# A change to a kernel

A Trainium2 kernel in raw Bass. Each change is traced through the code before it is run; then its result is given, and at the end why.

## The inputs

From the reference program:

~~~python
D_MODEL = 1024
BATCH = 1
SEQ = 512
DEPTH = 2
CHUNK = 64
N_MIXERS = 2
POOL_WINDOWS = (2, 4, 8, 16)
N_POOL_GROUPS = len(POOL_WINDOWS)
POOL_GROUP_DIM = D_MODEL // N_POOL_GROUPS
CONV_WIDTH = 3
D_FF = ((8 * D_MODEL // 3 + 255) // 256) * 256
N_SUB = 3
N_MOD = 3
RMS_EPS = 1e-6
N_POOL_LAYERS = (DEPTH + 1) // 2
N_CONV_LAYERS = DEPTH // 2
DEPTH_2 = 1
D_MIX = D_MODEL
SB_HEADS = 8
SB_HEAD_DIM = 64
D_SB = SB_HEADS * SB_HEAD_DIM
D_RG = D_MIX - D_SB
RG_BLOCKS = 8
RG_BLOCK_DIM = D_RG // RG_BLOCKS
CONV_WIDTH_2 = 4
RG_C = 8.0
D_IN_PROJ = 3 * D_SB + 2 * D_RG
Q_BLOCK = 128
PEER_HEADS = 8
PEER_N_KEYS = 128
PEER_N_EXPERTS = PEER_N_KEYS * PEER_N_KEYS
PEER_D_KEY = 256
PEER_HALF = PEER_D_KEY // 2
PEER_TOPK = 16
TOKEN_CHUNK = 128
EPS = 1e-6
_drawn_inputs = setup_inputs
def setup_inputs(seed=0):
    out = dict(first_inputs(seed))
    for name, value in second_inputs(seed + 1).items():
        if name != "x":
            out[name + "_2"] = value
    return out
def setup_inputs(seed=0):
    import zlib
    import numpy as np
    out = dict(_drawn_inputs(seed))
    spreads = {}
    factors = {'q_norm_2': 5.19,
     'k_norm_2': 5.398,
     'rg_b_a_2': 32.041,
     'rg_b_x_2': 8.0,
     'out_norm_sb_2': 9.241,
     'out_norm_rg_2': 9.088,
     'norm_ffn_2': 9.897}
    for name, (base, spread) in spreads.items():
        noise = np.random.default_rng([zlib.crc32(name.encode()), seed]).standard_normal(out[name].shape)
        drawn = base * np.exp(spread * noise) if base else spread * noise
        out[name] = __import__('jax').numpy.asarray(drawn.astype(out[name].dtype))
    for name, factor in factors.items():
        out[name] = (out[name] * factor).astype(out[name].dtype)
    return out
~~~

## The kernel

This version passes the check below. Parts that the changes do not touch are left out, as marked.

~~~python
import concourse.bass as bass
from concourse import mybir
import numpy as np
F32 = mybir.dt.float32
F32R = mybir.dt.float32r
BF16 = mybir.dt.bfloat16
U32 = mybir.dt.uint32
ALU = mybir.AluOpType
ACT = mybir.ActivationFunctionType
AXX = mybir.AxisListType.X
P = 128
T = 512
# ... lines 13 to 18 left out
LOOK = 3
SEG = {}
_at = 0
for _name, _n in (("ffn0_in", 2 * FT), ("ffn0_out", FT), ("pool", 2),
                  ("ffn1_in", 2 * FT), ("ffn1_out", FT),
                  ("ffn2_in", 2 * FT), ("ffn2_out", FT),
                  ("conv_in", 24), ("conv_out", 8),
                  ("ffn3_in", 2 * FT), ("ffn3_out", FT),
                  ("qk", 8), ("xr", 4), ("gr", 4), ("gates", 1), ("v", 4), ("mix_out", 8),
                  ("query", 16), ("up", 128), ("down", 128)):
    SEG[_name] = (_at, _n)
    _at += _n
NORM_TILES = (8, 8, 8, 8, 8, 8, 8, 8, 0, 0, 8)
ALL_NORMS = (0, 1, 2, 3, 4, 5, 6, 7, 10)
SQ_NORMS = (0, 1, 2, 3, 4, 5, 6, 10)
SPLIT_NORMS = (0, 2, 3, 4, 5, 7, 10)
XS_NORMS = (1, 2, 3, 4, 5, 7, 8, 10)
DEFERRED = (2, 3, 4, 5, 7, 8, 10)
OUT_ORDER = (4, 5, 6, 7, 0, 1, 2, 3)
OUT_AT = {1: 4, 3: 5, 5: 6, 7: 7, 12: 0, 17: 1}
LAG = 4
Z_BANK = (2, 3, 0, 1, 6)
V_BANK = (0, 1, 6, 7)
ZN = len(Z_BANK)
MEAN_COPY_AT = 10
RG_BANK = (2, 3, 6, 5)
SB_BANK = (0, 1, 4, 7)
DECAY_STEPS = 21
CORNER = {4: 0, 8: 4, 16: 12}
BAND = P + 16
N_GROUPS = _at
SMALL = {}
_at = 0
for _name, _n in (("ada_b", 18 * KT), ("norm_g", 6 * KT), ("pool_scale", KT),
                  ("conv_w", 3 * KT), ("final_g", KT), ("zero", KT), ("eps", 1), ("eps_sq", 1)):
    SMALL[_name] = _at
    _at += _n
N_SMALL = _at
SMALL2 = {}
_at = 0
for _name, _n in (("norm_mix", KT), ("q_gain", 1), ("k_gain", 1), ("conv_w2", 16), ("conv_b2", 4),
                  ("b_a", 4), ("b_x", 4), ("lam", 4), ("out_gain", KT), ("norm_ffn", KT),
                  ("zero2", KT), ("eps2", 1)):
    SMALL2[_name] = _at
    _at += _n
N_SMALL2 = _at
HEADS = 8
QK_BANK = (4, 5, 2, 3, 4, 5, 0, 1)
XR_BANK = (2, 3, 4, 5)
QUERY_BANK = (4, 5, 0, 1)
GR_BANK = (0, 1, 6, 7)
CT = 4
N_PLAIN = 5
BLK, MASK, MEAN_H, IDENT, IOTA = range(N_PLAIN)
TRI, ONES, IDENT_R, FAR = range(4)
AB_COLS = 768
AB_OFF = {1: (0, 384), 3: (384, 512), 2: (512, 768)}
PH = 8
HP = 2 * PH
NK = 128
TOP = 16
# ... lines 80 to 85 stand in the diff
TD = DT * P
LEADS = (16, 8, 8, 8)
GAPS = (16, 16, 8)
LEAD_AT = [sum(LEADS[:tt]) for tt in range(TT + 1)]
CHUNK_AT = [LEAD_AT[TT] + CHUNKS * j + sum(GAPS[:j]) for j in range(DT)]
assert CHUNK_AT[-1] + CHUNKS + GAPS[-1] == NK and all(n % 4 == 0 for n in LEADS + GAPS + (CHUNKS,))
PICKS = PH * TOP
PAIRS = ((0, 1, 16), (1, 4, 8), (4, 16, 4))
PAIR_AT = (0, 16, 40, 88)
NPAIR = PAIR_AT[-1]
RING = 4
LOWEST = -3.0e38
PIECE = 16
PIECES = NK // PIECE
UNITS = []
for _h in range(0, HEADS, 2):
    UNITS += [("outer", ((_h, 1, 0), (_h, 3, 384))), ("outer", ((_h + 1, 1, 0), (_h + 1, 3, 384))),
              ("middle", ((_h, 2, 0), (_h + 1, 2, 256))),
              ("whole", ((_h, 0, 0),)), ("whole", ((_h + 1, 0, 0),))]
PAIR = 5
LAST_OF_HEAD = {_h: PAIR * (_h // 2) + 3 + _h % 2 for _h in range(HEADS)}
TAKE_AT = {LAST_OF_HEAD[_h] + LAG + 2: _h for _h in range(HEADS)}
def lows_for(u):
    return PAIR * (u // PAIR) + max(u % PAIR, 2) + 1
def at(c, i, m):
    return c if i is None else i * m + c
def tiles_before(norms, n):
    return sum(NORM_TILES[m] for m in norms if m < n)
def scaled_before(n):
    return KT * XS_NORMS.index(n)
def build(nc, stream, ada, c_rows, smalls, consts, bands_in, smalls2, consts2, keys, u_rows, xin, out):
    KB = 1024
    def place(name, kib, shape, dt):
        return nc.alloc_sbuf_tensor_at(name, shape, dt, offset=base + int(kib * KB))
    base = (nc.sbuf_base + 63) // 64 * 64
    raw = place("raw", 0, [P, R, GB, P], F32)
    whi = place("whi", 16, [P, R, GB, P], F32R)
    wlo = place("wlo", 32, [P, R, GB, P], F32R)
    x = place("x", 48, [P, KT, T], F32)
    hhi = place("hhi", 64, [P, KT, T], F32R)
    hlo = place("hlo", 80, [P, KT, T], F32R)
    small = place("small", 96, [P, N_SMALL], F32)
    mod = place("mod", 97.25, [P, 18 * KT], F32)
    coef = place("coef", 97.875, [P, 2, 6 * KT], F32)
    ada_dot = place("ada_dot", 98.5, [P, KT], F32)
    one_col = place("one_col", 98.625, [P, 1], F32)
    corner_lo = place("corner_lo", 98.75, [P, 32], F32R)
    tok_std = place("tok_std", 98.9375, [P, 2 * TT], F32)
    tok_rstd = place("tok_rstd", 98.96875, [P, 2 * TT], F32)
    mean_d = place("mean_d", 99, [P, P], F32)
    uhi = place("uhi", 99.5, [P, FT, T], F32R)
    ulo = place("ulo", 143.5, [P, FT, T], F32R)
    silu = place("silu", 187.5, [P, 2, T], F32)
    u32 = place("u32", 191.5, [P, 2, T], F32)
    ada_raw = place("ada_raw", 195.5, [P, 2, D], F32)
    cond_row = place("cond_row", 203.5, [P, D], F32)
    first_raw = place("first_raw", 123.5, [P, KT, 2, D], F32)
# ... lines 143 to 197 left out
    r_gate = place("r_gate", 188.25, [P, CT, T], F32)
    i_gate = place("i_gate", 140, [P, CT, T], F32)
    a_dec = place("a_dec", 148, [P, CT, T], F32)
    tanh_a = place("tanh_a", 156, [P, CT, T], F32)
    qn = place("qn", 132, [P, 2, T], F32)
    cx = place("cx", 136, [P, 2, T], F32)
    sp = place("sp", 164, [P, 2, T], F32)
    ab_hi = [place(f"ab_hi{a}", at_kb, [P, 2, AB_COLS], F32R) for a, at_kb in enumerate((80, 88))]
    ab_lo = [place(f"ab_lo{a}", at_kb, [P, 2, AB_COLS], F32R) for a, at_kb in enumerate((168, 174))]
    whole_hi = place("whole_hi", 180, [P, 2, T], F32R)
    whole_lo = place("whole_lo", 184, [P, 2, T], F32R)
    w32 = place("w32", 188, [P, 2, T], F32)
    w_hi = place("w_hi", 192, [P, 2, T], F32R)
    w_lo = place("w_lo", 196, [P, 2, T], F32R)
    round_raw = place("round_raw", 195.5, [P, 4 * P], F32)
    small2 = place("small2", 202.5, [P, N_SMALL2], F32)
    decay = place("decay", 203, [P, 8, CT], F32)
    sq_plain = place("sq_plain", 203.25, [P, N_PLAIN, P], F32)
    sq_round = place("sq_round", 205.75, [P, 4, P], F32R)
    key32 = place("key32", 140, [P, HP, NK], F32)
    qt32 = place("qt32", 148, [P, 2, T], F32)
    top_v = place("top_v", 156, [P, PH, 2, TT, TOP], F32)
    top_i = place("top_i", 160, [P, PH, 2, TT, TOP], U32)
    top_b = place("top_b", 112, [P, PH, 2, TT, TOP], BF16)
    rest1 = place("rest1", 178, [P, TT, NK], F32)
    cand = place("cand", 122, [P, PH, NPAIR], F32)
    rest2 = place("rest2", 130, [P, PH, NPAIR], F32)
    is_pos = place("is_pos", 138, [P, PH, TOP, TOP], BF16)
    prod = place("prod", 142, [P, PH, TOP, TOP], BF16)
    best_v = place("best_v", 190, [P, PH, TOP], F32)
    best_p = place("best_p", 190.5, [P, PH, TOP], U32)
    pos_u = place("pos_u", 191, [P, 2, PH, TOP], U32)
    pos_f = place("pos_f", 125, [P, 2, PH, TOP], F32)
    row_step = place("row_step", 160, [P, PH, TT, TOP], BF16)
    row_at = place("row_at", 161, [P, TOP], BF16)
    pos_b = place("pos_b", 192, [P, 2, PH, TOP], BF16)
    below = place("below", 192.5, [P, PH, TOP], F32)
    expo = place("expo", 193, [P, PH, TOP], F32)
    esum = place("esum", 193.5, [P, 2, PH], F32)
    chosen = place("chosen", 194, [P, 3, PH * TOP], F32)
    iota_b = place("iota_b", 202, [P, P], BF16)
    hot_n = place("hot_n", 177, [P, 2, TC, P], F32)
    hot_m = place("hot_m", 185, [P, 2, TC, P], BF16)
    hot_w = place("hot_w", 189, [P, 2, TC, P], F32)
    pick = place("pick", 197, [P, 2, TD], BF16)
    pick_w = place("pick_w", 198.5, [P, TD], F32)
    row_v = place("row_v", 195.5, [P, PICKS], F32)
    gain0 = place("gain0", 200, [P, PICKS], F32)
    act_w = place("act_w", 200.5, [P, PICKS], F32)
    cell_u = place("cell_u", 201, [P, PICKS], U32)
    cell_v = place("cell_v", 201.5, [P, PICKS], U32)
    h_row = place("h_row", 172, [P, D], F32)
    dots = place("dots", 176, [P, PICKS], F32)
    gel = place("gel", 176.5, [P, PICKS], F32)
    ring = place("ring", 48, [P, RING, D], F32)
    spread = place("spread", 100, [P, NK, P], F32)
    g_ring = place("g_ring", 177, [P, 4, TD - P], F32)
    act_out = place("act_out", 164, [P, 4, TD], F32)
    act_in = place("act_in", 181, [P, 4, TD], F32)
    we32 = place("we32", 187, [P, 2, TD], F32)
    we = [place(f"we{s}", at_kb, [P, 2, TD], F32R) for s, at_kb in enumerate((190, 193, 196, 172))]
    x_back = place("x_back", 64, [P, KT, T], F32)
    y = place("y", 80, [P, TT, D], F32)
    expert_weights = nc.dram_tensor("expert_weights", (DT - 1, P, NK, P), F32).ap()
    expert_acts = nc.dram_tensor("expert_acts", (NK, P, TD), F32).ap()
    x_kept = nc.dram_tensor("x_kept", (P, KT, T), F32).ap()
    v_rows = stream.rearrange("c p g n -> (c p) (g n)")
    psum = [nc.alloc_psum_tensor(f"bank{b}", [P, T], F32) for b in range(8)]
    sems = {}
    def sem(name):
        if name not in sems:
            sems[name] = nc.alloc_semaphore(name)
        return sems[name]
    const_landed = sem("const_landed")
    raw_landed = [sem(f"raw_landed{s}") for s in range(R)]
    hi_ready = sem("hi_ready")
    lo_ready = sem("lo_ready")
    pe_groups = sem("pe_groups")
    x_ready = sem("x_ready")
    sq_ready = sem("sq_ready")
    sq_used = sem("sq_used")
    ms_ready = sem("ms_ready")
    std_ready = sem("std_ready")
    rstd_ready = sem("rstd_ready")
    xs_hi_ready = sem("xs_hi_ready")
    xs_ready = sem("xs_ready")
    shift_hi_ready = sem("shift_hi_ready")
    shifts_ready = sem("shifts_ready")
    shift_turned = sem("shift_turned")
    pair_scaled = sem("pair_scaled")
    pool_banks = sem("pool_banks")
    out_sq_ready = sem("out_sq_ready")
    out_sq_used = sem("out_sq_used")
    out_std_ready = sem("out_std_ready")
    mix_step = sem("mix_step")
    xn_ready = sem("xn_ready")
    hhi_ready = sem("hhi_ready")
    h_ready = sem("h_ready")
    silu_ready = sem("silu_ready")
    u_mul = sem("u_mul")
    uhi_ready = sem("uhi_ready")
    u_ready = sem("u_ready")
    cond_ready = sem("cond_ready")
    setup_done = sem("setup_done")
    cond_landed = sem("cond_landed")
    ada_landed = [sem(f"ada_landed{s}") for s in range(2)]
    first_landed = [sem(f"first_landed{k}") for k in range(KT)]
    ada_used = sem("ada_used")
    mod_ready = sem("mod_ready")
    coef_ready = sem("coef_ready")
    gate_ready = sem("gate_ready")
    bank_done = sem("bank_done")
    bands_hi = sem("bands_hi")
    wide_copied = sem("wide_copied")
    pool_z = sem("pool_z")
    pool_hi = sem("pool_hi")
    pool_ready = sem("pool_ready")
    pool_mixed = sem("pool_mixed")
    cgate_ready = sem("cgate_ready")
    cu_ready = sem("cu_ready")
    cv_step = sem("cv_step")
# ... lines 319 to 376 left out
    acts_stored = [sem(f"acts_stored{s}") for s in range(4)]
# ... lines 378 to 384 left out
    x_landed = sem("x_landed")
# ... lines 386 to 390 left out
    ring_used = sem("ring_used")
    gel_ready = sem("gel_ready")
# ... lines 393 to 416 left out
    assert FT == BODY * BODIES + 2 and ADA_AT[0] + BODIES == LATE and ADA_AT[1] + BODIES == ADA_AT[2] and ADA_AT[2] + BODIES == 18
    SUB_NORM = {0: 0, 1: 2, 2: 3, 3: 5}
    n_groups = N_GROUPS
    with nc.Block() as block:
        @block.sync
        def _(sp):
# ... lines 423 to 435 left out
            with sp.Fori(0, n) as i:
# ... lines 437 to 440 left out
            sp.wait_ge(ring_used, 2 * PICKS)
# ... lines 442 to 448 left out
        def _(pool):
# ... lines 450 to 454 left out
            def lo_range(first, last):
                n = (last - first) // R
                with pool.Fori(0, n) as i:
# ... lines 458 to 471 left out
            def gather(q):
                rows, cell = (u_rows, cell_u) if q < PICKS else (v_rows, cell_v)
                if q >= RING:
                    pool.wait_ge(ring_used, q - RING + 1)
                c = q % PICKS
# ... lines 477 to 480 left out
            for q in range(2 * PICKS):
                gather(q)
        @block.scalar
        def _(act):
# ... lines 485 to 529 left out
            def ffn(q):
# ... lines 531 to 553 left out
                with act.Fori(0, BODIES - 1) as i:
# ... lines 555 to 568 left out
                for half in range(2):
# ... lines 570 to 580 left out
                    with act.Fori(0, 2) as i:
# ... lines 582 to 698 left out
            for c in range(CT):
# ... lines 700 to 703 left out
                act.activation(gelu_out[:, c, :], psum[GR_BANK[c]][:, :], ACT.Gelu_apprx_tanh).then_inc(gelu_ready, 1)
# ... lines 705 to 783 left out
            act.dma_start(x_kept, x[:, :, :]).then_inc(x_stored, 16)
# ... lines 785 to 800 left out
            def store_acts(m, i):
                act.wait_ge(gelu_done, at(m + 1, i, 4))
                dst = expert_acts[m] if i is None else expert_acts[bass.ds(i * 4 + m, 1)].rearrange("a n t -> (a n) t")
                act.dma_start(dst, act_out[:, m % 4, :]).then_inc(acts_stored[m % 4], 16)
            def column(m, i, first=True):
# ... lines 806 to 808 left out
                if m >= 4:
                    act.wait_ge(acts_stored[m % 4], at(16 * (m // 4), i, 16))
                act.activation(act_out[:, m % 4, :], psum[4 + m % 4][:, 0:TD], ACT.Gelu_apprx_tanh).then_inc(gelu_done, 1)
                if m:
                    store_acts(m - 1, i)
            def columns_run(m0, n):
# ... lines 815 to 818 left out
                with act.Fori(0, n // 4) as i:
# ... lines 820 to 831 left out
                for half in range(2):
                    k = TC * (c % CHUNKS) + 4 * half
                    act.activation(spread[:, :, k:k + 4],
                                   psum[2 * (c % 2) + half][:, :].rearrange("p (m t) -> p m t", t=4), ACT.Copy).then_inc(spread_ready, 1)
            for tt in range(TT):
                columns_run(LEAD_AT[tt], LEADS[tt] - 4)
                act.wait_ge(below_ready, tt + 1)
                act.activation(expo[:, :, :], below[:, :, :], ACT.Exp).then_inc(exp_ready, 1)
                columns_run(LEAD_AT[tt + 1] - 4, 4)
            weigh(0)
            for j in range(DT):
                for k in range(CHUNKS):
                    c = CHUNKS * j + k
                    hi(up + CHUNK_AT[j] + k + LOOK)
                    if k == 1 and j:
                        act.wait_ge(spilled, 16 * PIECES * j)
                    if k:
                        take_rows(c - 1)
                    if k + 1 < CHUNKS:
                        weigh(c + 1)
                    column(CHUNK_AT[j] + k, None, False)
                take_rows(CHUNKS * j + CHUNKS - 1)
                act.wait_ge(spread_ready, 2 * CHUNKS * (j + 1))
                for k in range(GAPS[j] - 4 * (j == DT - 1)):
                    for p in (2 * k, 2 * k + 1):
                        if j < DT - 1 and p < PIECES:
                            rows = slice(PIECE * p, PIECE * p + PIECE)
                            act.dma_start(expert_weights[j][:, rows, :], spread[:, rows, :]).then_inc(spilled, 16)
                    if j < DT - 1 and k == GAPS[j] - 1:
                        weigh(CHUNKS * (j + 1))
                    column(CHUNK_AT[j] + CHUNKS + k, None)
            down = SEG["down"][0]
            def load_column(m, i):
                s = m % 4
                if m >= 4:
                    act.wait_ge(we_mul, at(m - 3, i, 4))
                if i is None:
                    g, a = expert_weights[:, :, m, :].rearrange("a n t -> n a t"), expert_acts[m]
                else:
                    g = expert_weights[:, :, bass.ds(i * 4 + m, 1), :].rearrange("a n m t -> n a (m t)")
                    a = expert_acts[bass.ds(i * 4 + m, 1)].rearrange("a n t -> (a n) t")
                act.dma_start(g_ring[:, s, :].rearrange("p (a t) -> p a t", a=DT - 1), g).then_inc(g_landed[s], 16)
                act.dma_start(act_in[:, s, :], a).then_inc(a_landed[s], 16)
            def out_step(m, i=None):
                if m >= AHEAD:
                    hi(down + m, i, 4)
                if m + 3 < NK:
                    load_column(m + 3, i)
                act.wait_ge(we_mul, at(m + 1, i, 4))
                if m >= WSLOTS:
                    act.wait_ge(pe_groups, at(down + m - WSLOTS + 1, i, 4))
                act.activation(we[m % WSLOTS][:, 0, :], we32[:, m % 2, :], ACT.Copy).then_inc(we_hi_ready, 1)
            for k in range(4):
                act.wait_ge(acts_stored[k], 16 * 3)
            for m in range(3):
                load_column(m, None)
            for k in range(4):
# ... lines 889 to 907 stand in the diff
            for tt in range(1, TT):
                act.wait_ge(y_sums, tt)
                act.activation(y[:, tt, T:D], psum[2 * tt + 1][:, :], ACT.Copy).then_inc(y_right, 1)
        @block.vector
        def _(dve):
            def ada_units(c, n, i=None, m=0):
                for u in range(c, c + n):
                    if u % KT == 0 and u >= 3 * KT:
                        dve.wait_ge(mod_ready, at(u // KT, i, m // KT))
                    dve.wait_ge(ada_landed[u % 2], at(16 * (u // 2 + 1 - KT), i, 8 * m))
                    dve.tensor_tensor_reduce(ada_raw[:, u % 2, :], ada_raw[:, u % 2, :], cond_row[:, :], 1.0, 0.0, ALU.mult, ALU.add,
                                             ada_dot[:, u % KT:u % KT + 1]).then_inc(ada_used, 1)
            def ada_finish(it, i=None, m=0):
                dve.wait_ge(ada_used, at(KT * (it + 1), i, KT * m))
                cols = mod[:, it * KT:(it + 1) * KT] if i is None else mod[:, bass.ds(i * KT + it * KT, KT)]
                bias = S("ada_b", it * KT, KT) if i is None else small[:, bass.ds(i * KT + (SMALL["ada_b"] + it * KT), KT)]
                dve.tensor_tensor(cols, ada_dot[:, :], bias, ALU.add).then_inc(mod_ready, 1)
            def scales(n):
                dve.wait_ge(mod_ready, 3 * n + 2)
                dve.scalar_tensor_tensor(coef[:, 0, n * KT:(n + 1) * KT], mod[:, (3 * n + 1) * KT:(3 * n + 2) * KT], 1.0,
                                         S("norm_g", n * KT, KT), ALU.add, ALU.mult).then_inc(coef_ready, 1)
                dve.wait_ge(coef_ready, n + 1)
            def gates(n, factor):
                dve.wait_ge(mod_ready, 3 * n + 3)
                dst, gate = coef[:, 1, n * KT:(n + 1) * KT], mod[:, (3 * n + 2) * KT:(3 * n + 3) * KT]
                if isinstance(factor, float):
                    dve.tensor_scalar(dst, gate, factor, None, ALU.mult).then_inc(gate_ready, 1)
                else:
                    dve.tensor_tensor(dst, gate, factor, ALU.mult).then_inc(gate_ready, 1)
                dve.wait_ge(gate_ready, n + 1)
            def add_square(n, k):
                s0 = tiles_before(SQ_NORMS, n)
                dve.wait_ge(sq_ready, s0 + k + 1)
                if k:
                    dve.wait_ge(sq_used, s0 + k)
                    dve.tensor_tensor(sqsum[:, :], sqsum[:, :], sq[:, k % 2, :], ALU.add).then_inc(sq_used, 1)
                else:
                    dve.tensor_copy(sqsum[:, :], sq[:, 0, :]).then_inc(sq_used, 1)
            def add_weighted(k):
                s0 = tiles_before(SQ_NORMS, 6)
                dve.wait_ge(sq_ready, s0 + k + 1)
                if k:
                    dve.wait_ge(sq_used, s0 + k)
                    dve.scalar_tensor_tensor(sqsum_g[:, :], sq[:, k % 2, :], gain_sq[:, k:k + 1], sqsum_g[:, :], ALU.mult, ALU.add)
                else:
                    dve.tensor_scalar(sqsum_g[:, :], sq[:, 0, :], gain_sq[:, 0:1], None, ALU.mult)
            def inverse_root(n):
                dve.wait_ge(std_ready, ALL_NORMS.index(n) + 1)
                dve.reciprocal(rstd[:, :], std[:, :]).then_inc(rstd_ready, 1)
                dve.wait_ge(rstd_ready, ALL_NORMS.index(n) + 1)
            def split_shift(n):
                shift = mod[:, 3 * n * KT:(3 * n + 1) * KT]
                dve.tensor_copy(shifts[:, :, 0], shift).then_inc(shift_hi_ready, 1)
                dve.wait_ge(shift_hi_ready, DEFERRED.index(n) + 1)
                dve.tensor_tensor(shifts[:, :, 1], shift, shifts[:, :, 0].bitcast(F32), ALU.subtract).then_inc(shifts_ready, 1)
            def scaled_low(n, k):
                dve.wait_ge(xs_hi_ready, scaled_before(n) + k + 1)
# ... lines 965 to 994 left out
            def decays():
# ... lines 996 to 1013 left out
                assert dstep[0] == DECAY_STEPS
            def ffn(q):
# ... lines 1016 to 1049 left out
                with dve.Fori(0, BODIES - 1) as i:
# ... lines 1051 to 1272 left out
            for u, (kind, parts) in enumerate(UNITS):
# ... lines 1274 to 1314 left out
            for r, half in enumerate((1, 0)):
# ... lines 1316 to 1347 left out
            def best_keys(t):
# ... lines 1349 to 1364 left out
                assert tops[0] == 5 * TT * (t + 1)
# ... lines 1366 to 1381 left out
            for z, (a0, a1, n) in enumerate(PAIRS):
# ... lines 1383 to 1388 left out
            cursor = [up + LOOK + LEAD_AT[TT], 0]
            def low(n=1):
                for c in range(cursor[0], cursor[0] + n):
                    lo(c)
                cursor[0] += n
            def dot(n=1):
                for q in range(cursor[1], cursor[1] + n):
                    dve.wait_ge(ring_landed[q % RING], 16 * (q // RING + 1))
                    dve.tensor_tensor_reduce(ring[:, q % RING, :], ring[:, q % RING, :], h_row[:, :], 1.0, 0.0, ALU.mult, ALU.add,
                                             dots[:, q:q + 1]).then_inc(ring_used, 1)
                cursor[1] += n
# ... lines 1400 to 1409 left out
            def best_pairs(tt):
                grid = [P, PH, TOP, TOP]
                seld()
                for z, (a0, a1, n) in enumerate(PAIRS):
# ... lines 1414 to 1464 left out
                    return
                sel(ins)
                sel(dve.scalar_tensor_tensor(cell_u[:, :], chosen[:, 0, :], float(NK), chosen[:, 1, :], ALU.mult, ALU.add))
                sel(dve.tensor_scalar(row_v[:, :], chosen[:, 1, :], float(P), float(P * SEG["down"][0]), ALU.mult, ALU.add))
                seld()
                dve.tensor_tensor(cell_v[:, :], row_v[:, :], chosen[:, 0, :], ALU.add).then_inc(cells_ready, 1)
            for tt in range(TT):
                best_pairs(tt)
            take_turned(TT - 2)
            dve.wait_ge(lo_ready, up + LOOK + LEAD_AT[TT])
            dve.wait_ge(h_row_ready, 2)
            def rows(c):
                s = c % 2
                if c >= 2:
                    dve.wait_ge(hot_used, c - 1)
                def numbers(n):
                    return iota_b[:, :].unsqueeze(1).to_broadcast([P, n, P])
                dve.tensor_tensor(hot_m[:, s, :, :], numbers(TC), hot_column(pick[:, 1, :], c, TC), ALU.is_equal).then_inc(hot_mark, 1)
                dve.tensor_tensor(hot_n[:, s, :, :], numbers(TC), hot_column(pick[:, 0, :], c, TC), ALU.is_equal).then_inc(hot_ready, 1)
            rows(0)
            for j in range(DT):
                for k in range(CHUNKS):
                    if k + 1 < CHUNKS:
                        rows(CHUNKS * j + k + 1)
                    low()
                    dot(2 - (k % 4 == 3))
                for k in range(GAPS[j] - 4 * (j == DT - 1)):
                    if j < DT - 1 and k == GAPS[j] - 2:
                        rows(CHUNKS * (j + 1))
                    low()
                    if j == DT - 1:
                        dot(2 - (k % 4 == 3))
                    elif k >= GAPS[j] - 8:
                        dot(2 - (k % 8 == 3) - (k % 8 == 7))
            down = SEG["down"][0]
            def out_step(m):
                dve.wait_ge(g_landed[m % 4], 16 * (m // 4 + 1))
                dve.wait_ge(a_landed[m % 4], 16 * (m // 4 + 1))
                if m >= 2:
                    dve.wait_ge(we_ready, m - 1)
                dve.tensor_tensor(we32[:, m % 2, 0:TD - P], act_in[:, m % 4, 0:TD - P], g_ring[:, m % 4, :], ALU.mult)
                dve.tensor_tensor(we32[:, m % 2, TD - P:TD], act_in[:, m % 4, TD - P:TD], spread[:, m, :], ALU.mult).then_inc(we_mul, 1)
                if m >= AHEAD:
                    low()
                dve.wait_ge(we_hi_ready, m + 1)
                dve.tensor_tensor(we[m % WSLOTS][:, 1, :], we32[:, m % 2, :], we[m % WSLOTS][:, 0, :].bitcast(F32),
                                  ALU.subtract).then_inc(we_ready, 1)
            def add_row(n=1):
                for q in range(cursor[1], cursor[1] + n):
                    c = q - PICKS
                    dve.wait_ge(ring_landed[q % RING], 16 * (q // RING + 1))
                    dve.wait_ge(ring_used, q)
                    dve.scalar_tensor_tensor(y[:, 0, :], ring[:, q % RING, :], act_w[:, c:c + 1], y[:, 0, :],
                                             ALU.mult, ALU.add).then_inc(ring_used, 1)
                cursor[1] += n
            dve.wait_ge(spread_ready, 2 * DT * CHUNKS)
            for k in range(4):
# ... lines 1522 to 1539 stand in the diff
                dve.tensor_copy(y[:, tt, 0:T], psum[2 * tt][:, :]).then_inc(y_left, 1)
        @block.tensor
        def _(pe):
            def three(bank, s, b, rhi, rlo, start, stop, last=None):
                pe.matmul(bank, whi[:, s, b, :], rhi, start=start, stop=False)
                pe.matmul(bank, whi[:, s, b, :], rlo, start=False, stop=False)
                return pe.matmul(bank, wlo[:, s, b, :], rhi, start=False, stop=stop)
            def row_group(bank, c, i=None, m=0, hi=None, lo=None, first=None, ready=h_ready):
                hi = hhi if hi is None else hi
                lo = hlo if lo is None else lo
                pe.wait_ge(lo_ready, at(c + 1, i, m))
                for k in range(GB):
                    if first is not None:
                        pe.wait_ge(ready, first + k + 1)
                    mm = three(bank, c % R, k, hi[:, k, :], lo[:, k, :], k == 0, k == GB - 1)
                mm.then_inc(pe_groups, 1)
            def first_pair(banks, c, first):
                pe.wait_ge(lo_ready, c + 2)
                for k in range(GB):
                    pe.wait_ge(hhi_ready, first + k + 1)
                    for g in range(2):
                        s = (c + g) % R
                        pe.matmul(banks[g][:, :], whi[:, s, k, :], hhi[:, k, :], start=k == 0, stop=False)
                        pe.matmul(banks[g][:, :], wlo[:, s, k, :], hhi[:, k, :], start=False, stop=False)
                for k in range(GB):
                    pe.wait_ge(h_ready, first + k + 1)
                    for g in range(2):
                        mm = pe.matmul(banks[g][:, :], whi[:, (c + g) % R, k, :], hlo[:, k, :], start=False, stop=k == GB - 1)
                        if k == GB - 1:
                            mm.then_inc(pe_groups, 1)
            def keep_busy(count):
                for _ in range(count):
                    pe.matmul(psum[6][:, 0:N_SMALL], mean_d[:, :], small[:, :], start=True, stop=True)
            def deferred_pair(n, banks, c):
                def shift_column(g, k, first=False, last=False):
                    s = (c + g) % R
                    out = psum[6][:, 2 * g:2 * g + 2]
                    pe.matmul(out, whi[:, s, k, :], shifts[:, k, :], start=first, stop=False, skip_group_check=True)
                    return pe.matmul(out, wlo[:, s, k, :], shifts[:, k, :], start=False, stop=last, skip_group_check=True)
                shifted = n < 6
                pe.wait_ge(lo_ready, c + 2)
                pe.wait_ge(x_ready, KT * (min(n, 8) - 1 - (n == 7)) + (7 if n in (5, 10) else 4))
                if shifted:
                    pe.wait_ge(shifts_ready, DEFERRED.index(n) + 1)
                for k in range(GB):
                    pe.wait_ge(xs_hi_ready, scaled_before(n) + k + 1)
                    for g in range(2):
                        s = (c + g) % R
                        pe.matmul(banks[g][:, :], whi[:, s, k, :], xs_hi[n][:, k, :], start=k == 0, stop=False)
                        pe.matmul(banks[g][:, :], wlo[:, s, k, :], xs_hi[n][:, k, :], start=False, stop=False)
                    if shifted:
                        shift_column(0, k, first=k == 0)
                    if k == 4:
                        mean_square(6 if n == 7 else n)
                        if n == 7:
                            pe.matmul(psum[6][:, :], mean_d[:, :], sqsum_g[:, :], start=True, stop=True).then_inc(ms_ready, 1)
                for k in range(GB):
                    pe.wait_ge(xs_ready, scaled_before(n) + k + 1)
# ... lines 1598 to 1606 left out
            def ffn(q, h_first):
# ... lines 1608 to 1621 left out
                with pe.Fori(0, BODIES - 1) as i:
# ... lines 1623 to 1643 left out
                for half in range(2):
# ... lines 1645 to 1647 left out
                    with pe.Fori(0, 2) as i:
# ... lines 1649 to 1777 left out
            def scores(u):
# ... lines 1779 to 1783 left out
                for p, (h, i, off) in enumerate(UNITS[u][1]):
# ... lines 1785 to 1817 left out
            def weighted(u):
# ... lines 1819 to 1822 left out
                for p, (h, i, off) in enumerate(parts):
# ... lines 1824 to 1924 left out
            def column(m, i):
# ... lines 1926 to 1929 left out
                row_group(psum[4 + m % 4][:, 0:TD], up + m, i, 4, hi=hhi[:, :, P:T], lo=hlo[:, :, P:T])
            def columns_run(m0, n):
                if m0 == 0:
                    for m in range(4):
                        column(m, None)
                        if m < 3:
                            keyed_scores(HP - 3 + m)
                    m0, n = 4, n - 4
                with pe.Fori(0, n // 4) as i:
                    for m in range(m0, m0 + 4):
                        column(m, i)
            def sums(c):
                s = c % 2
                pe.wait_ge(hot_ready, c + 1)
                pe.wait_ge(weights_ready, c + 1)
                if c >= 2:
                    pe.wait_ge(spread_ready, 2 * (c - 1))
                for k in range(TC):
                    out = psum[2 * s + k // 4][:, :].rearrange("p (m t) -> p t m", t=4)[:, k % 4, :]
                    mm = pe.matmul(out, hot_n[:, s, k, :], hot_w[:, s, k, :], start=True, stop=True)
                mm.then_inc(hot_used, 1)
            for tt in range(TT):
                columns_run(LEAD_AT[tt], LEADS[tt])
                if tt == 0:
                    continue
                pe.wait_ge(chosen_ready, tt)
                if tt >= 2:
                    pe.wait_ge(pick_step, 2 * (tt - 1))
                for part in range(3):
                    mm = pe.matmul(psum[0][:, part * P:(part + 1) * P], chosen[:, part, :], sq_plain[:, IDENT, :], start=True, stop=True)
                mm.then_inc(turned, 1)
            for j in range(DT):
                for k in range(CHUNKS):
                    column(CHUNK_AT[j] + k, None)
                    sums(CHUNKS * j + k)
                columns_run(CHUNK_AT[j] + CHUNKS, GAPS[j])
            down = SEG["down"][0]
            def turn_x(tt):
                for k in range(KT):
                    mm = pe.matmul(psum[2 * tt + k // 4][:, (k % 4) * P:(k % 4 + 1) * P], x_back[:, k, tt * P:(tt + 1) * P],
                                   sq_plain[:, IDENT, :], start=tt == 0 and k % 4 == 0, stop=tt == 0 and k % 4 == 3, skip_group_check=True)
                if tt == 0:
                    mm.then_inc(x_turned, 1)
            def out_rows(m, i=None):
                c = down + m
                pe.wait_ge(lo_ready, at(c + 1, i, 4))
                pe.wait_ge(we_ready, at(m + 1, i, 4))
                last = m == NK - 1
                for tt in range(1, TT):
                    if m == 0 and tt == 2:
                        pe.wait_ge(gelu_done, NK)
                    toks = slice((tt - 1) * P, tt * P)
                    for half in range(2):
                        rh, rl = (w[:, c % R, 4 * half:4 * half + 4, :].rearrange("p b n -> p (b n)") for w in (whi, wlo))
                        bank = psum[2 * tt + half][:, :]
                        pe.matmul(bank, we[m % WSLOTS][:, 0, toks], rh, start=m == 0, stop=False, skip_group_check=True)
                        pe.matmul(bank, we[m % WSLOTS][:, 1, toks], rh, start=False, stop=False, skip_group_check=True)
                        mm = pe.matmul(bank, we[m % WSLOTS][:, 0, toks], rl, start=False, stop=last, skip_group_check=True)
                    if last:
                        mm.then_inc(y_sums, 1)
# ... lines 1990 to 2002 stand in the diff
def columns(v):
    return np.ascontiguousarray(np.asarray(v).reshape(-1, P).T)
def rows_as_groups(w):
    w = np.asarray(w)
    n = w.shape[1] // P
    return w.reshape(KT, P, n, P).transpose(2, 1, 0, 3)
def layout(x, c, ada_w, ada_b, norm_g, ffn_w_in, ffn_w_out, pool_w, pool_scale, conv_w_in, conv_w, conv_w_out, final_g,
           norm_mix_2, w_in_2, q_norm_2, k_norm_2, conv_w_2, conv_b_2, rg_w_a_2, rg_b_a_2, rg_w_x_2, rg_b_x_2, rg_lambda_2,
           out_norm_sb_2, out_norm_rg_2, w_out_2, norm_ffn_2, peer_w_query_2, peer_sub_keys_2, peer_u_2, peer_v_2):
    A = np.asarray
    parts = []
    def ffn(l, s):
        g = rows_as_groups(A(ffn_w_in)[l, s])
        parts.append(np.stack([g[:FT], g[FT:]], 1).reshape(2 * FT, P, GB, P))
        w = A(ffn_w_out)[l, s].reshape(FT // 2, 2, P, 2, 4, P)
        parts.append(w.transpose(3, 0, 2, 1, 4, 5).reshape(FT, P, GB, P))
    ffn(0, 0)
    pw = A(pool_w)[0].reshape(2, 2, 2, P, 2, P)
    parts.append(pw.transpose(0, 3, 1, 2, 4, 5).reshape(2, P, GB, P))
    ffn(0, 1)
    ffn(1, 0)
    g = rows_as_groups(A(conv_w_in)[0])
    parts.append(np.stack([g[8:16], g[16:24], g[0:8]], 1).reshape(24, P, GB, P))
    parts.append(rows_as_groups(A(conv_w_out)[0]))
    ffn(1, 1)
    g = rows_as_groups(A(w_in_2)[0])
    parts.append(g[0:8])
    parts.append(g[12:16])
    parts.append(g[16:20])
    gates = np.zeros((1, P, GB, P), np.float32)
    for b in range(8):
        for part, w in enumerate((rg_w_a_2, rg_w_x_2)):
            r = slice(64 * (b % 2), 64 * (b % 2) + 64)
            gates[0, r, 2 * (b // 2) + part, r] = A(w)[0, b]
    parts.append(gates)
    v = A(w_in_2)[0][:, 1024:1536].reshape(4, 2, P, 4, P)
    parts.append(v.transpose(0, 2, 1, 3, 4).reshape(4, P, GB, P))
    parts.append(rows_as_groups(A(w_out_2)[0]))
    parts.append(rows_as_groups(A(peer_w_query_2)[0].reshape(D, HP * P)))
    u = A(peer_u_2)[0].reshape(NK, NK, KT, P).transpose(1, 3, 2, 0)
    v = A(peer_v_2)[0].reshape(NK, NK, KT, P).transpose(1, 0, 2, 3)
    parts.append(u)
    parts.append(v)
    sub_keys = np.ascontiguousarray(A(peer_sub_keys_2)[0].reshape(HP, NK, P).transpose(2, 0, 1))
    stream = np.concatenate(parts)
    ada = np.ascontiguousarray(A(ada_w).transpose(0, 2, 1)).reshape(18 * KT, P, D)
    c_rows = np.tile(A(c).reshape(1, D), (P, 1))
    smalls = np.concatenate([columns(A(ada_b)), columns(A(norm_g)), columns(A(pool_scale)), columns(A(conv_w)),
                             columns(A(final_g)), np.zeros((P, KT), np.float32), np.full((P, 1), 1e-6, np.float32), np.full((P, 1), 1e-12, np.float32)], 1)
    consts = np.full((P, P), 1 / D, np.float32)
    row, col = np.arange(P)[:, None], np.arange(BAND)[None, :]
    bands_in = np.zeros((P, 4, 2, BAND))
    for g, w in enumerate((2, 4, 8, 16)):
        inside = (row <= col) & (col < row + w)
        bands_in[:, g, 0] = inside / np.minimum(col + 1, w) - (row == col)
        bands_in[:, g, 1] = inside / w - (row == col)
    bands_in = bands_in.reshape(P, 4, 2 * BAND).astype(np.float32)
# ... lines 2060 to 2084 left out
~~~

## The check

Each version is built for the chip and then run in the instruction-level simulator with its race detector on. The run must end, and the outputs must be finite and agree with the reference within bounds. A version can fail by a data race, a semaphore race, a deadlock, NaN or inf, wrong values, a read of memory that it has not written, or a refusal by the build. The simulator fills memory that was never written with NaN and refuses most reads of bytes that still belong to an earlier tile.

## Change 1, to the kernel above

~~~diff
--- before.py
+++ after.py
@@ -80,6 +80,7 @@
 TT = T // P
 TC = 8
 AHEAD = 3
+ROWS_AT = 12
 WSLOTS = 4
 CHUNKS = P // TC
 DT = TT - 1
@@ -889,19 +890,20 @@
                 column(NK - 4 + k, None)
                 if k:
                     out_step(k - 1)
-            act.dma_start(x_back[:, :, :], x_kept).then_inc(x_landed, 16)
             store_acts(NK - 1, None)
-            act.wait_ge(ring_used, PICKS)
-            act.activation(gel[:, :], dots[:, :], ACT.Gelu_apprx_tanh).then_inc(gel_ready, 1)
-            for m in range(3, 8):
+            for m in range(3, ROWS_AT):
+                if m == 8:
+                    act.dma_start(x_back[:, :, :], x_kept).then_inc(x_landed, 16)
+                    act.wait_ge(ring_used, PICKS)
+                    act.activation(gel[:, :], dots[:, :], ACT.Gelu_apprx_tanh).then_inc(gel_ready, 1)
                 out_step(m)
             for k in range(4):
                 act.wait_ge(acts_stored[k], 16 * NK // 4)
             act.wait_ge(x_turned, 1)
             for half in range(2):
                 act.activation(y[:, 0, half * T:(half + 1) * T], psum[half][:, :], ACT.Copy).then_inc(y0_ready, 1)
-            with act.Fori(0, (NK - 12) // 4) as i:
-                for m in range(8, 12):
+            with act.Fori(0, (NK - ROWS_AT - 4) // 4) as i:
+                for m in range(ROWS_AT, ROWS_AT + 4):
                     out_step(m, i)
             for m in range(NK - 4, NK):
                 out_step(m)
@@ -1522,18 +1524,20 @@
                 low()
                 if k:
                     out_step(k - 1)
-                dot(2 + (k == 3))
-            assert cursor == [down + AHEAD, PICKS]
-            out_step(3)
+                dot()
+            for m in range(3, 8):
+                out_step(m)
+                dot()
+            assert cursor == [down + 8, PICKS]
+            for m in range(8, ROWS_AT):
+                out_step(m)
             dve.wait_ge(gel_ready, 1)
             dve.tensor_tensor(act_w[:, :], gel[:, :], gain0[:, :], ALU.mult).then_inc(act_w_ready, 1)
-            for m in range(4, 8):
-                out_step(m)
             dve.wait_ge(y0_ready, 2)
             dve.wait_ge(act_w_ready, 1)
-            for m in range(8, NK):
+            for m in range(ROWS_AT, NK):
                 out_step(m)
-                add_row(1 + (m % 15 == 8))
+                add_row(1 + (m % 10 == 2))
             assert cursor == [n_groups, 2 * PICKS]
             for tt in range(1, TT):
                 dve.wait_ge(y_sums, tt)
@@ -1990,13 +1994,14 @@
                 if not last:
                     mm.then_inc(pe_groups, 1)
             pe.wait_ge(spread_ready, 2 * DT * CHUNKS)
-            for m in range(4):
+            for m in range(ROWS_AT):
                 out_rows(m)
-            pe.wait_ge(x_landed, 16)
-            for tt in range(TT):
-                turn_x(tt)
-            with pe.Fori(0, (NK - 8) // 4) as i:
-                for m in range(4, 8):
+                if m == ROWS_AT - 2:
+                    pe.wait_ge(x_landed, 16)
+                    for tt in range(TT):
+                        turn_x(tt)
+            with pe.Fori(0, (NK - ROWS_AT - 4) // 4) as i:
+                for m in range(ROWS_AT, ROWS_AT + 4):
                     out_rows(m, i)
             for m in range(NK - 4, NK):
                 out_rows(m)
~~~

### Trace

1. Hunks in order.
- `ROWS_AT = 12` is a new constant.
- Scalar queue: the load of `x_back`, the wait `ring_used >= PICKS` and the `gel` activation move from before `out_step(3)` to just before `out_step(8)`. The straight part now runs m = 3..11, and the `Fori` covers m = 12 on.
- Vector queue: the last nine dots are spread out, one per k and one after each of `out_step(3..7)`. `act_w` is formed after `out_step(11)`, and `add_row` starts at m = 12 with extra rows at `m % 10 == 2`.
- Tensor queue: 12 straight `out_rows`, with the x turn after m = 10, then the `Fori` from 12.
- Touched: `ring`, `h_row`, `dots`, `gel`, `act_w`, `x_back`, `we`, `y`, banks 0 to 7, and `ring_used`, `we_*`, `x_landed`, `x_turned`, `gel_ready`, `y0_ready`.

2. Counts of dots. The old loop did 2+2+2+3 = 9 and ended at `PICKS` = 128, so it starts at q = 119. The new loop does q = 119..122 for k = 0..3, then q = 123..127 after m = 3..7, total 128. `low()` runs 4 times in the k loop and once each in `out_step(3..7)`. The old assert put the cursor at `down + 3` after the four, so it is now `down + 8`. The assert `[down + 8, PICKS]` holds.

3. Counts of rows. m = 12..127 gives 116 rows, and `m % 10 == 2` holds at 12, 22, ..., 122, which is 12 more. Total 128, so the cursor ends at 256 = `2 * PICKS`. The lows for m = 8..127 bring the other cursor to `down + 128`, as the final assert wants.

4. Loop ranges. (128 - 12 - 4) // 4 = 28 trips on both the Scalar and Tensor queues. They cover m = 12..15 first, 68..71 on trip 14 and 120..123 last, then the tail does 124..127. `load_column(m + 3, i)` at its largest is column 108 + 18 = 126, inside 128. Slots `m % 4` keep their phase, since 12 is a multiple of 4.

5. Could the new turn of x hang? The Tensor queue at m = 10 has passed `out_rows(10)` and waits `x_landed >= 16`. The load is issued on the Scalar queue before `out_step(8)`, and nothing ahead of it there needs `turn_x`. `out_step(11)` needs `pe_groups >= down + 8`, met by `out_rows(7)`. `act.wait_ge(x_turned, 1)` comes after `out_step(11)`, so the turn can happen first. The Vector queue waits `y0_ready` only after `out_step(11)`, and the Scalar queue's `out_step(11)` needs `we_mul >= 12`, which comes earlier. No cycle.

6. Is the later load of `x_back` safe? It fills 64..80 KiB, the old `hhi`, which the columns read. It was already issued after the last column's activation and now goes later still. The turn writes banks 0 and 1 with start flags for tt = 0, and adds with `start=False` for tt = 1..3 on banks opened at m = 0. Adding after m = 10 instead of m = 3 gives the same sum up to rounding.

7. Which waits went with the moved block? `act.wait_ge(ring_used, PICKS)` used to stand ahead of `out_step(3)` on the Scalar queue, and on the Vector queue all 128 dots stood ahead of `out_step(3)`. What did those orders protect? A dot reads `h_row[:, :]`, placed at 172 KiB with shape [P, 1024] F32: 4 KiB, so 172..176. The slots are `we` at `(190, 193, 196, 172)`, shape [P, 2, TD]. `DT = TT - 1` = 3 gives `TD` = 384 and 2 × 384 × 4 = 3072 bytes. Slot 3 is therefore 172..175, inside `h_row`. m = 3 is the first user of slot 3.

8. By hand around m = 3, Vector queue:
- k = 3: `low()`, `out_step(2)`, dot 122. Slots 0, 1 and 2 only, so `h_row` is intact.
- `out_step(3)`: the second multiply raises `we_mul` to 4. The Scalar queue wakes on `we_mul >= 4` and writes `we[3][:, 0, :]`, 172..173.5 KiB. Its other waits (those of the `raw`/hi work and of `load_column(6)`) do not concern the dots, and `ring_used` is no longer awaited here.
- The Vector queue waits `we_hi_ready >= 4`, then the subtraction writes `we[3][:, 1, :]`, 173.5..175 KiB, raising `we_ready` to 4.
- dot 123 waits only `ring_landed[3] >= 16 * 31`, then reads `h_row` 172..176.

9. Does anything order the subtraction's write before dot 123's read? The wait on `ring_landed` comes from a gather DMA that has no tie to `we_ready`. The Trainium skill's VectorE page says that the pipeline drain does not make a same-engine read after write safe without a semaphore. The kernel agrees in `add_row`, which takes `dve.wait_ge(ring_used, q)` before it rereads `y`. Here no wait on `we_ready >= 4` stands in between, so the two accesses to 173.5..175 KiB are unordered. The first such wait for 4 is in `out_step(5)`, `dve.wait_ge(we_ready, m - 1)`.

10. What about the values? Whichever way the accesses fall, the first 384 columns of `h_row` have been replaced by the high part of column 3's weights before dot 123, because the Vector queue waited for `we_hi_ready`. Columns 384..767 become the low part. Dots 123..127 are thus computed on 768 foreign columns. `gel`, `act_w` and then `y[:, 0, :]` would carry five wrong experts per token in the last tile. At m = 7 slot 3 is rewritten and dot 127 follows with the same missing wait.

11. Remaining places. `gel` at 176.5 and `dots` at 176..176.5 lie clear of `g_ring` (177..181) and of slot 3. The `gel` activation waits `ring_used >= 128`, so it sees all the dots. `act_w` is guarded by `gel_ready` and `act_w_ready`. The gathers for q >= 128 wait for their ring slot through `ring_used`. None of these adds a fault.

12. Weighing. The counts, loop ranges and waits for the x turn close. The overlap of `we[3]` with `h_row` does not: dots 123..127 were moved behind the first use of slot 3. Two consequences follow on every schedule: an unordered write and read at dot 123, and wrong values in token tile 0. The race is met first, in the run itself with the race detector on, while the values would be compared only at the end. The forecast is a data race between the subtraction of `out_step(3)` and dot 123, with wrong values as the alternative if the detector let the same-engine pair through.

Verdict before the run: it fails with a data race (chance of passing: 3 in 100).

### Result

The version read memory that it had not written, or went out of bounds.

~~~text
RuntimeError: Attempt to read data for sbuf tensor h_row_183 (id: 140) accessed memory that's potentially conflicting with
  - we3_195 (line 120, 
~~~

## Trying a fix

Steps 7, 8 and 10 found it: `h_row_183` (id 140) is what dot 123 reads, and `we3_195` owns its bytes. The message is cut after "line 120, ". Slot 3 needs bytes outside `h_row`; 92..95 KiB, inside `y[:, 3, :]`, lets the dots stay spread.

~~~diff
--- before.py
+++ after.py
@@ -257,5 +257,5 @@
     act_in = place("act_in", 181, [P, 4, TD], F32)
     we32 = place("we32", 187, [P, 2, TD], F32)
-    we = [place(f"we{s}", at_kb, [P, 2, TD], F32R) for s, at_kb in enumerate((190, 193, 196, 172))]
+    we = [place(f"we{s}", at_kb, [P, 2, TD], F32R) for s, at_kb in enumerate((190, 193, 196, 92))]
     x_back = place("x_back", 64, [P, KT, T], F32)
     y = place("y", 80, [P, TT, D], F32)
~~~

Slot 3 no longer touches `h_row`. Its new bytes were `hlo`, whose last reader is column 127, likely awaited before that column's activation. `y[:, 3, :]` is written only after `y_sums` reaches 3, behind the last matmul on slot 3, while `y[:, 0, :]` ends at 84 KiB. The risks are a left-out tenant of 92..95 KiB and a conflict check coarser than bytes. A pass is likely. Chance of passing: 85 in 100.

The patched version passed the check.

The pass confirms that slot 3 at 92 KiB clears the refusal with every line of the change kept; the patched version was not run on a chip. The patch cures the fault and adds no wait. Slot 3 now depends on `y[:, 3, :]` being written after the last matmul. That column 127's reads of `hlo` are awaited in time, and that no left-out tensor needs 92..95 KiB then, were guesses at left-out lines; the run reported no conflict there.

## Why change 1 failed

The rule is the check's own: most reads are refused while their bytes hold another tensor's data. The kernel before the change has the same placement. There all 128 dots preceded `out_step(3)` on the Vector queue, and the Scalar queue waited `ring_used >= PICKS` before its own. A chip would be harmed too: by the code's waits, at least the first 384 columns of `h_row` are overwritten before dots 123 to 127 (not run).

The trace in hindsight. Steps 7 to 10 reached the real overlap and the right dots. Step 12 went wrong, in "The race is met first", which made a data race the forecast. It weighed the race detector only against the comparison of values at the end, and left out the simulator's refusal of reads of another tensor's bytes. The high half is written and awaited through `we_hi_ready` before dot 123, so that read meets foreign bytes even if every access were ordered. The stated check lists such a refusal.

The race of step 9 on the low half rests on the VectorE page, but no run reported it. The patched version has neither that race nor the wrong values, since slot 3 no longer touches `h_row`.

The words "the last tile" in step 10 do not hold. By its place in the sequence the affected output is the first tile: `add_row` writes `y[:, 0, :]`, and `turn_x(0)` fills its banks from tokens 0 to 127.

To carry over. When reads of a hand-placed buffer are moved later, list every tensor sharing its byte range and find that tensor's first write after the buffer is filled. If that write is already ordered before a moved read, expect a refusal over the bytes' owner even where there is no race, since adding a wait after that write would not restore the data.
